# MoE phase: right-side SBUF pools regrouped so that one more fixed-expert weight chunk is loaded ahead of the expert loop

A Trainium2 kernel in Tile, reviewed for correctness before it was run.

## The reference

~~~python
import jax, jax.numpy as jnp
from jax import lax
import numpy as np
D_MODEL = 2048
BATCH = 1
SEQ = 256
DEPTH = 1
D_MIX = D_MODEL
HEAD_DIM = 128
ATT_HEADS = (D_MIX // 2) // HEAD_DIM
D_ATT = ATT_HEADS * HEAD_DIM
D_RNN = D_MIX - D_ATT
RNN_BLOCKS = 8
RNN_BLOCK = D_RNN // RNN_BLOCKS
CONV_WIDTH = 4
LRU_C = 8.0
Q_BLOCK = 128
COL_Q = 0
COL_K = COL_Q + D_ATT
COL_V = COL_K + D_ATT
COL_F = COL_V + D_ATT
COL_RX = COL_F + ATT_HEADS
COL_RG = COL_RX + D_RNN
D_IN_PROJ = COL_RG + D_RNN
N_GROUPS = 4
EXPERTS_PER_GROUP = 8
N_EXPERTS = N_GROUPS * EXPERTS_PER_GROUP
TOP_K_INNER = 2
D_EXPERT = D_MODEL // 8
D_PLE = 256
FORGET_BIAS_INIT = 2.0
EPS = 1e-6
kernel_name = "hymba_fox_rglru_hmoe_layer"
def rms_norm(x, gain):
    x32 = x.astype(jnp.float32)
    y = x32 * lax.rsqrt(jnp.mean(x32 * x32, axis=-1, keepdims=True) + EPS)
    return (y * gain.astype(jnp.float32)).astype(x.dtype)
def forgetting_attention(q, k, v, log_f):
    b, s, h, dh = q.shape
    nb = s // Q_BLOCK
    scale = dh ** -0.5
    c = jnp.cumsum(log_f, axis=1).transpose(0, 2, 1)
    kh = k.transpose(0, 2, 1, 3)
    vh = v.transpose(0, 2, 1, 3)
    q_blocks = q.transpose(0, 2, 1, 3).reshape(b, h, nb, Q_BLOCK, dh).transpose(2, 0, 1, 3, 4)
    c_blocks = c.reshape(b, h, nb, Q_BLOCK).transpose(2, 0, 1, 3)
    k_pos = jnp.arange(s, dtype=jnp.int32)
    starts = jnp.arange(nb, dtype=jnp.int32) * Q_BLOCK
    def one_block(args):
        qb, cb, start = args
        logits = jnp.einsum('bhqd,bhkd->bhqk', qb, kh,
                            preferred_element_type=jnp.float32) * scale
        logits = logits + cb[..., :, None] - c[:, :, None, :]
        q_pos = start + jnp.arange(Q_BLOCK, dtype=jnp.int32)
        causal = k_pos[None, :] <= q_pos[:, None]
        logits = jnp.where(causal, logits, -jnp.inf)
        probs = jax.nn.softmax(logits, axis=-1)
        return jnp.einsum('bhqk,bhkd->bhqd', probs.astype(vh.dtype), vh)
    out = lax.map(one_block, (q_blocks, c_blocks, starts))
    return out.transpose(1, 0, 3, 2, 4).reshape(b, s, h * dh)
def causal_depthwise_conv(x, w, bias):
    y = lax.conv_general_dilated(
        x, w[:, None, :].astype(x.dtype), window_strides=(1,),
        padding=[(CONV_WIDTH - 1, 0)],
        dimension_numbers=('NWC', 'WIO', 'NWC'),
        feature_group_count=x.shape[-1])
    return y + bias
def rg_lru(x, w_a, b_a, w_i, b_i, lam):
    b, s, d = x.shape
    xb = x.reshape(b, s, RNN_BLOCKS, RNN_BLOCK)
    r = jax.nn.sigmoid(jnp.einsum('bsni,nij->bsnj', xb, w_a).reshape(b, s, d) + b_a)
    i = jax.nn.sigmoid(jnp.einsum('bsni,nij->bsnj', xb, w_i).reshape(b, s, d) + b_i)
    log_a = -LRU_C * r.astype(jnp.float32) * jax.nn.softplus(-lam.astype(jnp.float32))
    a = jnp.exp(log_a)
    u = jnp.sqrt(-jnp.expm1(2.0 * log_a)) * (i * x).astype(jnp.float32)
    def combine(left, right):
        a1, b1 = left
        a2, b2 = right
        return a1 * a2, a2 * b1 + b2
    _, h = lax.associative_scan(combine, (a, u), axis=1)
    return h.astype(x.dtype)
def hierarchical_moe(hn, w_router_group, w_router_expert, w_gate, w_up, w_down):
    b, s, d = hn.shape
    t = hn.reshape(b * s, d)
    g_probs = jax.nn.softmax(jnp.dot(t, w_router_group, preferred_element_type=jnp.float32), axis=-1)
    g_w, g_idx = lax.top_k(g_probs, 1)
    e_logits = jnp.dot(t, w_router_expert, preferred_element_type=jnp.float32)
    e_logits = e_logits.reshape(-1, N_GROUPS, EXPERTS_PER_GROUP)
    e_in_group = jnp.take_along_axis(e_logits, g_idx[:, :, None], axis=1)[:, 0]
    top_l, top_i = lax.top_k(e_in_group, TOP_K_INNER)
    weights = jax.nn.softmax(top_l, axis=-1) * g_w
    ids = g_idx * EXPERTS_PER_GROUP + top_i
    comb = jnp.sum(jax.nn.one_hot(ids, N_EXPERTS, dtype=jnp.float32) * weights[..., None], axis=1)
    out = jnp.zeros((b * s, d), jnp.float32)
    for e in range(N_EXPERTS):
        hid = jax.nn.silu(t @ w_gate[e]) * (t @ w_up[e])
        out = out + (hid @ w_down[e]).astype(jnp.float32) * comb[:, e:e + 1]
    return out.astype(hn.dtype).reshape(b, s, d)
def setup_inputs(seed: int = 0) -> dict:
    key = jax.random.key(seed)
    ks = jax.random.split(key, 32)
    f32 = jnp.float32
    def nrm(k, shape, scale):
        return jax.random.normal(k, shape, f32) * scale
    def gain(k, shape):
        return 1.0 + 0.02 * jax.random.normal(k, shape, f32)
    u = jax.random.uniform(ks[12], (DEPTH, D_RNN), f32, 0.9, 0.999)
    s_lam = u ** (1.0 / LRU_C)
    lru_lambda = jnp.log(s_lam) - jnp.log1p(-s_lam)
    return {
        "x": nrm(ks[0], (BATCH, SEQ, D_MODEL), 1.0),
        "p": nrm(ks[1], (DEPTH, BATCH, SEQ, D_PLE), 1.0),
        "mix_norm": gain(ks[2], (DEPTH, D_MODEL)),
        "w_in": nrm(ks[3], (DEPTH, D_MODEL, D_IN_PROJ), D_MODEL ** -0.5),
        "b_forget": FORGET_BIAS_INIT + 0.1 * jax.random.normal(ks[4], (DEPTH, ATT_HEADS), f32),
        "q_norm": gain(ks[5], (DEPTH, HEAD_DIM)),
        "k_norm": gain(ks[6], (DEPTH, HEAD_DIM)),
        "conv_w": nrm(ks[7], (DEPTH, CONV_WIDTH, D_RNN), CONV_WIDTH ** -0.5),
        "conv_b": nrm(ks[8], (DEPTH, D_RNN), 0.02),
        "w_rec_gate": nrm(ks[9], (DEPTH, RNN_BLOCKS, RNN_BLOCK, RNN_BLOCK), RNN_BLOCK ** -0.5),
        "b_rec_gate": nrm(ks[10], (DEPTH, D_RNN), 0.02),
        "w_in_gate": nrm(ks[11], (DEPTH, RNN_BLOCKS, RNN_BLOCK, RNN_BLOCK), RNN_BLOCK ** -0.5),
        "b_in_gate": nrm(ks[13], (DEPTH, D_RNN), 0.02),
        "lru_lambda": lru_lambda,
        "w_out": nrm(ks[14], (DEPTH, D_MIX, D_MODEL), D_MIX ** -0.5),
        "ffn_norm": gain(ks[15], (DEPTH, D_MODEL)),
        "w_router_group": nrm(ks[16], (DEPTH, D_MODEL, N_GROUPS), D_MODEL ** -0.5),
        "w_router_expert": nrm(ks[17], (DEPTH, D_MODEL, N_EXPERTS), D_MODEL ** -0.5),
        "w_expert_gate": nrm(ks[18], (DEPTH, N_EXPERTS, D_MODEL, D_EXPERT), D_MODEL ** -0.5),
        "w_expert_up": nrm(ks[19], (DEPTH, N_EXPERTS, D_MODEL, D_EXPERT), D_MODEL ** -0.5),
        "w_expert_down": nrm(ks[20], (DEPTH, N_EXPERTS, D_EXPERT, D_MODEL), D_EXPERT ** -0.5),
        "ple_norm": gain(ks[21], (DEPTH, D_MODEL)),
        "w_ple_gate": nrm(ks[22], (DEPTH, D_MODEL, D_MODEL), D_MODEL ** -0.5),
        "w_ple_up": nrm(ks[23], (DEPTH, D_PLE, D_MODEL), D_PLE ** -0.5),
    }
def reference(x, p, mix_norm, w_in, b_forget, q_norm, k_norm, conv_w, conv_b,
              w_rec_gate, b_rec_gate, w_in_gate, b_in_gate, lru_lambda, w_out,
              ffn_norm, w_router_group, w_router_expert, w_expert_gate,
              w_expert_up, w_expert_down, ple_norm, w_ple_gate, w_ple_up):
    h = x
    b, s, _ = x.shape
    for i in range(DEPTH):
        hn = rms_norm(h, mix_norm[i])
        proj = hn @ w_in[i]
        q = rms_norm(proj[..., COL_Q:COL_K].reshape(b, s, ATT_HEADS, HEAD_DIM), q_norm[i])
        k = rms_norm(proj[..., COL_K:COL_V].reshape(b, s, ATT_HEADS, HEAD_DIM), k_norm[i])
        v = proj[..., COL_V:COL_F].reshape(b, s, ATT_HEADS, HEAD_DIM)
        log_f = jax.nn.log_sigmoid((proj[..., COL_F:COL_RX] + b_forget[i]).astype(jnp.float32))
        att_out = forgetting_attention(q, k, v, log_f)
        rx = causal_depthwise_conv(proj[..., COL_RX:COL_RG], conv_w[i], conv_b[i])
        rnn = rg_lru(rx, w_rec_gate[i], b_rec_gate[i], w_in_gate[i], b_in_gate[i], lru_lambda[i])
        rnn_out = jax.nn.gelu(proj[..., COL_RG:D_IN_PROJ], approximate=True) * rnn
        h = h + jnp.concatenate([att_out, rnn_out], axis=-1) @ w_out[i]
        hn = rms_norm(h, ffn_norm[i])
        h = h + hierarchical_moe(hn, w_router_group[i], w_router_expert[i],
                                 w_expert_gate[i], w_expert_up[i], w_expert_down[i])
        gate = jax.nn.sigmoid(rms_norm(h, ple_norm[i]) @ w_ple_gate[i])
        h = h + gate * (p[i] @ w_ple_up[i])
    return h
_drawn_inputs = setup_inputs
def setup_inputs(seed=0):
    import zlib
    import numpy as np
    out = dict(_drawn_inputs(seed))
    spreads = {}
    factors = {'mix_norm': 3.762,
     'q_norm': 6.427,
     'k_norm': 6.849,
     'b_rec_gate': 8.0,
     'b_in_gate': 8.0,
     'ffn_norm': 2.916,
     'ple_norm': 8.0}
    for name, (base, spread) in spreads.items():
        noise = np.random.default_rng([zlib.crc32(name.encode()), seed]).standard_normal(out[name].shape)
        drawn = base * np.exp(spread * noise) if base else spread * noise
        out[name] = __import__('jax').numpy.asarray(drawn.astype(out[name].dtype))
    for name, factor in factors.items():
        out[name] = (out[name] * factor).astype(out[name].dtype)
    return out
~~~

## The kernel before

This version passed the check below.

Parts that the change does not touch are left out, as marked.

~~~python
from collections import deque
from contextlib import ExitStack
import concourse.bass as bass
import concourse.tile as tile
from concourse import bass_utils, mybir
from concourse.bass import ds, ts
from concourse.masks import make_identity
from concourse._compat import with_exitstack
F32 = mybir.dt.float32
F32R = mybir.dt.float32r
BF16 = mybir.dt.bfloat16
I32 = mybir.dt.int32
U32 = mybir.dt.uint32
AF = mybir.ActivationFunctionType
ALU = mybir.AluOpType
AX = mybir.AxisListType
PSUM = bass.MemoryType.PSUM
P = 128
S = 256
D = 2048
KT = D // P
NH = 8
DH = 128
NE = 32
CAP = 64
EPS = 1e-6
RING = 6
RING2 = 4
RING3 = 7
NEG = 1e30
WARM = 12
LIGHT = 32
HEAVY = 4
BLOCKS = ((0, 512), (512, 512), (1024, 512), (1536, 512))
FIXED = 8
ROUNDS = tuple((LIGHT, tuple(range(j, j + 4))) for j in range(0, FIXED, 4)) + tuple(
    (CAP, (j, j + 1)) for j in range(FIXED, FIXED + HEAVY, 2)) + tuple(
    (LIGHT, tuple(range(j, j + 4))) for j in range(FIXED + HEAVY, NE, 4))
QUADS = tuple(range(FIXED // 4))
PAIRED = tuple(range(len(QUADS), len(QUADS) + HEAVY // 2))
EARLY = 4
FRONT = [8 * g + k for g in range(4) for k in range(FIXED // 4)]
EXPERTS = FRONT + [e for e in range(NE) if e not in FRONT]
# ... lines 44 to 57 left out
def hymba_layer_kernel(ctx, tc, x, xT, gains, w_in, w_f, rnn_v, w_gates, qk_g, b_f, w_out,
# ... lines 59 to 61 left out
    const = ctx.enter_context(tc.tile_pool(name="const", bufs=1))
    ring = ctx.enter_context(tc.tile_pool(name="ring", bufs=RING))
    psum1 = ExitStack()
    acc = psum1.enter_context(tc.tile_pool(name="acc", bufs=4, space=PSUM))
    tps = psum1.enter_context(tc.tile_pool(name="tps", bufs=4, space=PSUM))
    slots = deque([ring] * RING)
    def slot():
        pool = slots.popleft()
        slots.append(pool)
        return pool.tile([P, 2048], F32, tag="w", name="wchunk")
# ... lines 72 to 75 left out
    def bank(pool, tag):
        return pool.tile([P, 512], F32, tag=tag, name=tag)
    gain_sb = const.tile([P, 3, KT], F32, name="gain_sb")
    nc.scalar.dma_start(gain_sb, gains)
    rnnv = const.tile([P, 8, 8], F32, name="rnnv")
    nc.scalar.dma_start(rnnv, rnn_v)
    qkg = const.tile([P, 2], F32, name="qkg")
    nc.scalar.dma_start(qkg, qk_g)
    bf_sb = const.tile([96, 1], F32, name="bf_sb")
    nc.scalar.dma_start(bf_sb, b_f)
    h = const.tile([P, 2, D], F32, name="h")
# ... lines 87 to 89 left out
    prep = ctx.enter_context(tc.tile_pool(name="prep", bufs=4, side="right"))
    rx_pool = phase1.enter_context(tc.tile_pool(name="mixp", bufs=1, side="right"))
    xstack = ExitStack()
    xpool = xstack.enter_context(tc.tile_pool(name="xpool", bufs=1))
    w1 = ExitStack()
    wk = w1.enter_context(tc.tile_pool(name="wk", bufs=1, side="right"))
    xh = [xpool.tile([P, 4, S], F32R, name=f"xh{c}") for c in range(4)]
    xl = [xpool.tile([P, 4, S], F32R, name=f"xl{c}") for c in range(4)]
# ... lines 98 to 115 left out
    mh = rx_pool.tile([P, KT, S], F32R, name="mh")
    ml = rx_pool.tile([P, KT, S], F32R, name="ml")
    ident = const.tile([P, P], F32, name="ident")
    make_identity(nc, ident)
    ones = const.tile([P, P], F32, name="ones")
    nc.vector.memset(ones, 1.0)
    copied = const.tile([P, 1], F32, name="copied")
# ... lines 123 to 127 left out
    tri = const.tile([P, P], F32, name="tri")
    nc.gpsimd.memset(tri, 0.0)
    nc.gpsimd.affine_select(tri, tri, [[-1, P]], ALU.is_ge, NEG, base=0, channel_multiplier=1)
    mhalf = const.tile([P, 16], F32, name="mhalf")
    nc.gpsimd.memset(mhalf, -0.5)
    wg = wk.tile([P, 2, 8, P], F32, name="wg")
# ... lines 134 to 136 left out
    WB = 12
    rstd = const.tile([P, 2], F32, name="rstd")
    rbc = wk.tile([P, S], F32, name="rbc")
    def load_x():
        for tb in range(2):
            nc.sync.dma_start(h[:, tb, :], x[tb * P:(tb + 1) * P, :])
        ss = wk.tile([P, 2], F32, name="ss")
        for tb in range(2):
            junk = wk.tile([P, D], BF16, tag="v", name="junk", bufs=2)
# ... lines 146 to 148 left out
        for tb in range(2):
            dg = wk.tile([P, P], F32, tag="w2", name="dg", bufs=WB)
# ... lines 151 to 153 left out
    def split_unit(raw):
        uh = prep.tile([P, 512], F32R, tag="uh", name="uh")
        ul = prep.tile([P, 512], F32R, tag="ul", name="ul")
# ... lines 157 to 160 left out
    def proj_chT(nb, mid=None):
        ps = [bank(acc, "acc") for _ in range(2)]
        for kc in range(4):
            if kc == 3 and mid is not None:
                mid()
            if nb == 0 and kc < 3:
                w = slot()
                split_x(kc, w)
            else:
                if nb == 0:
                    split_x(kc)
                w = chunk(w_in[nb, kc])
            for j in range(4):
# ... lines 174 to 176 left out
                for blk in range(4):
                    o = ps[blk // 2][:, (blk % 2) * S:(blk % 2 + 1) * S]
                    cs = slice(blk * P, (blk + 1) * P)
                    first = kt == 0 and blk % 2 == 0
                    last = kt == KT - 1 and blk % 2 == 1
                    nc.tensor.matmul(o, uh[:, cs], a, start=first, stop=False)
                    nc.tensor.matmul(o, uh[:, cs], b, start=False, stop=False)
                    nc.tensor.matmul(o, ul[:, cs], a, start=False, stop=last)
        return ps
    def proj_tok(nb):
# ... lines 187 to 199 left out
    sp8 = wk.tile([P, 2, 8], F32, name="sp8")
    def rnn_const():
        lam = rnnv[:, 7, :]
        e = wk.tile([P, 8], F32, name="sp_e")
        nc.scalar.activation(e, lam, AF.Abs)
        nc.scalar.activation(e, e, AF.Exp, scale=-1.0)
        l1 = wk.tile([P, 8], F32, name="sp_l")
        log1p_exp_neg(nc, lambda nm: wk.tile([P, 8], F32, name=nm), l1, e)
        m = wk.tile([P, 8], F32, name="sp_m")
# ... lines 209 to 212 left out
    def w2(nm):
        return wk.tile([P, 2, S], F32, tag="w2", name=nm, bufs=WB)
    def rnn_half(n0, px, pg):
        rb = rbc[:, None, :].to_broadcast([P, 2, S])
        zs, ys = [], []
        for j in range(2):
            rxp = wk.tile([P, 2, S + 4], F32, tag="rxp", name="rxp", bufs=2)
# ... lines 220 to 224 left out
            for b in range(2):
# ... lines 226 to 228 left out
                for k in (2, 1, 0):
                    nc.vector.scalar_tensor_tensor(y[:, b, :], rxp[:, b, k + 1:k + 1 + S], rnnv[:, k, n:n + 1],
                                                   y[:, b, :], ALU.mult, ALU.add)
            zs.append(z)
            ys.append(y)
        for z in zs:
            nc.scalar.activation(z, z, AF.Gelu_apprx_tanh)
        rs, gs, ths, das = [], [], [], []
        for j in range(2):
            r, i = w2("r"), w2("i")
            for q, dst in ((0, r), (1, i)):
# ... lines 240 to 243 left out
                for b in range(2):
                    n = n0 + 2 * j + b
                    nc.scalar.activation(dst[:, b, :], ps[:, b * S:(b + 1) * S], AF.Sigmoid,
                                         bias=rnnv[:, 5 + q, n:n + 1])
            rs.append(r)
            gs.append(i)
        for out_, f, q in ((ths, AF.Tanh, 0), (das, AF.Exp, 1)):
            for j in range(2):
                t = w2("tha")
                for b in range(2):
                    n = n0 + 2 * j + b
                    nc.scalar.activation(t[:, b, :], rs[j][:, b, :], f, scale=sp8[:, q, n:n + 1])
                out_.append(t)
        for j in range(2):
            r, i, th, a = rs[j], gs[j], ths[j], das[j]
# ... lines 259 to 273 left out
    cT = wk.tile([P, 2, NH], F32, name="cT")
    c3 = wk.tile([96, S], BF16, name="c3")
    sel = wk.tile([96, NH, P], BF16, name="sel")
    def forget():
        wfr = wk.tile([P, KT, NH], F32, tag="w2", name="wfr", bufs=WB)
        nc.scalar.dma_start(wfr, w_f)
        wf = wk.tile([P, KT, 2, NH], F32R, tag="w2", name="wf", bufs=WB)
        nc.scalar.activation(wf[:, :, 0, :], wfr, AF.Copy)
        nc.vector.tensor_tensor(wf[:, :, 1, :], wfr, wf[:, :, 0, :].bitcast(F32), ALU.subtract)
        fold8 = wk.tile([16, NH], F32, name="fold8")
        nc.vector.tensor_tensor(fold8, ident[0:16, 0:NH], ident[0:16, NH:16], ALU.add)
        sel8 = wk.tile([96, NH], F32, name="sel8")
# ... lines 286 to 288 left out
        for kt in range(KT):
            for k, t in enumerate(X(kt)):
                nc.tensor.matmul(ps[0:16, :S], wf[:, kt, :, :].rearrange("p a b -> p (a b)"), t,
                                 start=kt + k == 0, stop=kt + k == KT)
        fs = wk.tile([16, S], F32, tag="w2", name="fs", bufs=WB)
        nc.vector.tensor_tensor(fs, ps[0:16, :S], rbc[0:16, :], ALU.mult)
        fw = wk.tile([16, 12, NH], F32, tag="w2", name="fw", bufs=WB)
# ... lines 296 to 299 left out
        z, e, l1, c_sb = [wk.tile([96, S], F32, tag="w2", name=nm, bufs=WB) for nm in ("fz", "fe", "fl", "c_sb")]
# ... lines 301 to 303 left out
        log1p_exp_neg(nc, lambda nm: wk.tile([96, S], F32, tag="w2", name=nm, bufs=WB), l1, e)
# ... lines 305 to 318 left out
    gqk = wk.tile([P, 1], F32, name="gqk")
    def normed(ps, nm):
        ss = wk.tile([P, 2, 4], F32, tag="qss", name="qss", bufs=2)
        for tb in range(2):
            for hh in range(4):
                jk = wk.tile([P, P], BF16, tag="jk", name="jk", bufs=2)
                nc.scalar.activation(jk, ps[tb][:, hh * P:(hh + 1) * P], AF.Square, scale=rstd[:, tb:tb + 1],
                                     accum_out=ss[:, tb, hh:hh + 1])
        sc = wk.tile([P, 2, 4], F32, tag="qsc", name="qsc", bufs=2)
# ... lines 328 to 330 left out
        for hh in range(4):
            o = wk.tile([P, 2, P], F32, tag="qkn", name=nm, bufs=8)
            for tb in range(2):
                nc.vector.tensor_scalar(o[:, tb, :], ps[tb][:, hh * P:(hh + 1) * P], sc[:, tb, hh:hh + 1], None, ALU.mult)
            outs.append(o)
        return outs
    def evac_v(ps):
        v = wk.tile([P, 2, 512], F32, tag="v", name="v", bufs=2)
# ... lines 339 to 341 left out
    def attention(hd, qn, kn, v):
# ... lines 343 to 348 left out
        qkT = wk.tile([P, 4, P], F32, tag="qkT", name="qkT", bufs=2)
# ... lines 350 to 353 left out
        csm = wk.tile([P, 3, P], F32, tag="csm", name="csm", bufs=2)
# ... lines 355 to 361 left out
        pr = wk.tile([P, 3, P], F32, tag="pr", name="pr", bufs=2)
# ... lines 363 to 365 left out
        mx = wk.tile([P, 6], F32, tag="mx", name="mx", bufs=2)
# ... lines 367 to 376 left out
        pT = wk.tile([P, 3 * P], F32, tag="pT", name="pT", bufs=2)
# ... lines 378 to 395 left out
    for g in range(2):
        qn = normed(proj_tok(4 + 3 * g), "qn")
        kn = normed(proj_tok(5 + 3 * g), "kn")
        v = evac_v(proj_tok(6 + 3 * g))
        half.append((qn, kn, v))
        if g == 0:
            for hd in range(4):
# ... lines 403 to 423 left out
    const2 = ctx.enter_context(tc.tile_pool(name="const2", bufs=1, reuse_waits="tile"))
    rank_bc = const2.tile([P, 2, NE], F32, name="rank_bc")
    row0 = const2.tile([P, NE], F32, name="row0")
    first_at = const2.tile([P, FIXED], F32, name="first_at")
    pos23 = const2.tile([P, 2, 2], F32, name="pos23")
    ku = const2.tile([P, NE], F32, name="ku")
    slot_id = const2.tile([P, len(ROUNDS)], F32, name="slot_id")
    dest = const2.tile([P, 2, 2], F32, name="dest")
    ids = const2.tile([P, NE], I32, name="ids")
    starts = const2.tile([P, NE], I32, name="starts")
    wr = const2.tile([P, 2, 2, 2], F32, name="wr")
    scat8 = const2.tile([P, S], F32R, name="scat8")
    cap_t = rnnv.rearrange("p a b -> p (a b)").rearrange("p (a e) -> p a e", a=2)
    overn = const2.tile([P, 1], I32, name="overn")
    off = const2.tile([P, NE], F32, name="off")
    iota = const2.tile([P, P], F32, name="iota")
    pos01 = const2.tile([P, 2, 2], F32, name="pos01")
    ring2 = ctx.enter_context(tc.tile_pool(name="ring2", bufs=RING2, reuse_waits="tile"))
# ... lines 442 to 446 left out
    w1.close()
    r3 = ExitStack()
    ring3 = r3.enter_context(tc.tile_pool(name="ring3", bufs=RING3, reuse_waits="tile"))
    slots.extend([ring3] * RING3)
    rt = phase1.enter_context(tc.tile_pool(name="rt", bufs=1, side="right", reuse_waits="tile"))
    wrt = rt.tile([P, KT, 36], F32, name="wrt")
    nc.scalar.dma_start(wrt, w_rt)
    nc.gpsimd.iota(iota, [[1, P]], base=0, channel_multiplier=0, allow_small_or_imprecise_dtypes=True)
    nc.gpsimd.iota(slot_id, [[P, len(ROUNDS)]], base=0, channel_multiplier=1, allow_small_or_imprecise_dtypes=True)
    nc.gpsimd.iota(ku, [[512, NE]], base=0, channel_multiplier=0, allow_small_or_imprecise_dtypes=True)
    grp = rt.tile([P, 4, 8], F32, name="grp")
# ... lines 458 to 462 left out
    lower = rt.tile([P, P], BF16, name="lower")
    nc.gpsimd.memset(lower, 1.0)
    nc.gpsimd.affine_select(lower, lower, [[1, P]], ALU.is_gt, 0.0, base=0, channel_multiplier=-1)
    ones_bf = rt.tile([P, P], BF16, name="ones_bf")
    nc.gpsimd.memset(ones_bf, 1.0)
    fold = rt.tile([P, 36], F32, name="fold")
    nc.vector.tensor_tensor(fold, ident[:, 0:36], ident[:, 64:100], ALU.add)
    lgs = rt.tile([P, S], F32, name="lgs")
    nc.gpsimd.memset(lgs, 0.0)
    ss2 = rt.tile([P, 2, 4], F32, name="ss2")
    w_out_steps(0, ps0, range(8))
    w_out_evac(0, ps0)
    def router_chunk(n, lg):
        hT = rt.tile([P, 4, S], F32, tag="hT", name="hT", bufs=2)
        for a in range(2):
# ... lines 478 to 482 left out
            for b in range(2):
                kt = 4 * n + 2 * a + b
                g = gain_sb[:, 1, kt:kt + 1]
                if b == 0:
                    nc.scalar.activation(hT[:, 2 * a + b, :], ps[:, b * S:(b + 1) * S], AF.Copy, scale=g)
                else:
                    nc.vector.tensor_scalar(hT[:, 2 * a + b, :], ps[:, b * S:(b + 1) * S], g, None, ALU.mult)
        for j in range(4):
# ... lines 491 to 493 left out
        for tb in range(2):
            jk = rt.tile([P, 512], BF16, tag="rjk", name="rjk", bufs=2)
# ... lines 496 to 526 left out
    def split_h(n):
        for tb in range(2):
            a = prep.tile([P, 512], F32R, tag="uh", name="hh")
            b = prep.tile([P, 512], F32R, tag="ul", name="hl")
            hs = h[:, tb, n * 512:(n + 1) * 512]
            nc.scalar.activation(a, hs, AF.Copy)
            nc.gpsimd.tensor_tensor(b, hs, a.bitcast(F32), ALU.subtract)
            hsplit.append((a, b))
    rstd2 = const2.tile([P, 2], F32, name="rstd2")
    nc.vector.tensor_reduce(rstd2, ss2, AX.X, ALU.add)
# ... lines 537 to 549 left out
    g8 = const2.tile([P, 2, 8], F32, name="g8")
    nc.gpsimd.memset(g8, -NEG)
    e32 = rt.tile([P, 2, NE], F32, name="e32")
    oh = const2.tile([P, 2, 2, NE], F32, name="oh")
    asg = const2.tile([P, 2, NE], BF16, name="asg")
    mg = const2.tile([P, 2, 8], F32, name="mg")
    me = const2.tile([P, 2, 8], F32, name="me")
    ig = rt.tile([P, 2, 8], U32, name="ig")
    ie = rt.tile([P, 2, 8], U32, name="ie")
    fi = const2.tile([P, 1], F32, name="fi")
    gm = const2.tile([P, 2, NE], F32, name="gm")
    gn = const2.tile([P, 2, NE], F32, name="gn")
    wt = const2.tile([P, 2, 8], F32, name="wt")
# ... lines 563 to 584 left out
    pos = rt.tile([P, 2, FIXED], F32, name="pos")
# ... lines 586 to 589 left out
    pj = rt.tile([P, 2, 2, FIXED], F32, name="pj")
    nc.vector.tensor_tensor(pj, oh[:, :, :, 0:FIXED], pos[:, :, None, :].to_broadcast([P, 2, 2, FIXED]), ALU.mult)
    nc.vector.tensor_reduce(pos01, pj, AX.X, ALU.add)
    skey = const2.tile([P, 3, NE], F32, name="skey")
    rks = const2.tile([P, 2, NE], F32, name="rks")
    cns = const2.tile([P, NE], F32, name="cns")
# ... lines 596 to 651 left out
    def by_count():
# ... lines 653 to 655 left out
        cmp = srt.tile(wide, BF16, tag="cmp", name="cmp")
# ... lines 657 to 679 left out
        over = srt.tile(wide, BF16, tag="cmp", name="over")[:, 0:4, :]
# ... lines 681 to 684 left out
    def scatter_map():
        slots.remove(ring3)
        held = ring3.tile([P, 8, S], F32R, tag="w", name="held")
        scat.extend(held[:, k, :] for k in range(8))
        scat.append(scat8)
        pt = bank(p_t, "t")
        for k in range(2):
            for tb in range(2):
                dg = mw.tile([P, P], F32, tag="q", name="dg")
                nc.vector.tensor_scalar(dg, ident, dest[:, tb, k:k + 1], None, ALU.mult)
                nc.tensor.matmul(pt[:, (2 * k + tb) * P:(2 * k + tb + 1) * P], ones, dg, start=True, stop=True)
        rows = srt.tile([P, 2, S], F32, tag="cmp", name="rows")
        nc.vector.tensor_copy(rows.rearrange("p a b -> p (a b)"), pt)
        yield
        for r in range(len(ROUNDS)):
            if r:
                yield
            nc.vector.tensor_scalar(scat[r], rows[:, 0, :], slot_id[:, r:r + 1], None, ALU.is_equal)
            nc.vector.scalar_tensor_tensor(scat[r], rows[:, 1, :], slot_id[:, r:r + 1], scat[r].bitcast(F32),
                                           ALU.is_equal, ALU.add)
    dram = ctx.enter_context(tc.tile_pool(name="dram", bufs=1, space=bass.MemoryType.DRAM))
    h1 = dram.tile([P, 2, D], F32, name="h1")
    nc.scalar.dma_start(h1, h)
    phase1.close()
    psum1.close()
    moe = ExitStack()
    mw = moe.enter_context(tc.tile_pool(name="mw", bufs=2, side="right", reuse_waits="tile"))
    gath = ExitStack()
    xsp = gath.enter_context(tc.tile_pool(name="xsp", bufs=1, side="right", reuse_waits="tile"))
    ahead, gates = {}, []
    sel23 = [xsp.tile([P, 512], F32R, name=f"sel23{tb}") for tb in range(2)]
    def load_fixed(p, g):
        nc.sync.dma_start(ahead[p, g], w_fx[p, g])
    early = [(p, EARLY) for p in range(FIXED // 2)]
    keys = deque((p, g) for g in range(8) for p in range(FIXED // 2) if (p, g) not in early)
    def next_fixed():
        key = keys.popleft()
        ahead[key] = slot()
        load_fixed(*key)
    with tc.tile_pool(name="early", bufs=len(early), side="right", reuse_waits="tile") as pool:
        for key in early:
            ahead[key] = pool.tile([P, 2048], F32, tag="w", name="wchunk")
        for _ in range(len(slots)):
            next_fixed()
        for key in early:
            load_fixed(*key)
    xst = gath.enter_context(tc.tile_pool(name="xst", bufs=1, side="right", reuse_waits="tile"))
    xsT = [xst.tile([P, 2, 512], F32, name=f"xsT{g}") for g in range(8)]
    srt = gath.enter_context(tc.tile_pool(name="srt", bufs=1, side="right", reuse_waits="tile"))
    ohd = srt.tile([P, 2, 2, NE], F32, name="ohd")
    p_s1, p_y, p_o, p_t = [moe.enter_context(tc.tile_pool(name=n, bufs=2, space=PSUM, reuse_waits="tile"))
                           for n in ("p_s1", "p_y", "p_o", "p_t")]
    iota256 = mw.tile([P, S], F32, tag="sg", name="iota256", bufs=1)
    nc.gpsimd.iota(iota256, [[1, S]], base=1, channel_multiplier=0, allow_small_or_imprecise_dtypes=True)
    sel01 = srt.tile([P, 2, S], F32R, tag="cmp", name="sel01")
# ... lines 740 to 747 left out
    def gather(i):
        half, g = divmod(i, 8)
        if half == 0:
            ps = bank(p_t, "t") if g % 2 == 0 else bank(p_o, "o")
            outs = [ps[:, 0:S], ps[:, S:2 * S]]
        else:
            outs = [bank(p_t, "t"), bank(p_o, "o")]
        for j, o in enumerate(outs):
            c = slice(((2 * g + j) % 4) * P, ((2 * g + j) % 4 + 1) * P)
            for tb in range(2):
                a, b = hsplit[2 * (i // 2) + tb]
                sel = sel23[tb] if half else sel01[:, tb, :]
                nc.tensor.matmul(o, a[:, c], sel, start=tb == 0, stop=False)
                nc.tensor.matmul(o, b[:, c], sel, start=False, stop=tb == 1)
        return outs
    def evacuate(i, outs):
        half, g = divmod(i, 8)
        got = []
        for j, o in enumerate(outs):
            gn_ = gain_sb[:, 1, 2 * g + j:2 * g + j + 1]
            to = xsT[g][:, j, :] if half else xsp.tile([P, S], F32, tag="xs", name="xa", bufs=4)
            if j == 0:
                nc.scalar.activation(to, o, AF.Copy, scale=gn_)
            else:
                nc.vector.tensor_scalar(to, o, gn_, None, ALU.mult)
            got.append(to)
        return got
    def engine_of(r):
        return nc.scalar if r == PAIRED[0] else nc.vector
    def offsets(r):
        width, who = ROUNDS[r]
        return [engine_of(r).value_load(starts[0:1, u:u + 1], min_val=0, max_val=512 - width) for u in who]
    def copies(r, g, offs):
        width = ROUNDS[r][0]
        xs = xsp.tile([P, 2, P], F32, tag="xs", name="xs", bufs=4)
        for i, o in enumerate(offs):
            to, src = xs[:, :, i * width:(i + 1) * width], xsT[g][:, :, ds(o, width)]
            if engine_of(r) is nc.scalar:
                nc.scalar.activation(to, src, AF.Copy)
            else:
                nc.vector.tensor_copy(to, src)
        return [xs[:, j, :] for j in range(2)]
    def stage1(r, g, xs, ws, s1):
        width = ROUNDS[r][0]
        for j in range(2):
            kt = 2 * g + j
            for i, w in enumerate(ws):
                nc.tensor.matmul(s1[i * width:(i + 1) * width, :], xs[j][:, i * width:(i + 1) * width],
                                 w[:, j * 512:(j + 1) * 512], start=kt == 0, stop=kt == KT - 1)
    def slot_masks(r):
        masks = []
        for tb in range(2):
            q = mw.tile([P, 2, P], F32, tag="q", name="q")
            d = mw.tile([P, 2], F32, tag="d", name="d")
            nc.gpsimd.tensor_scalar(d, dest[:, tb, :], float(-P * r), None, ALU.add)
            for k in range(2):
                nc.gpsimd.tensor_scalar(q[:, k, :], iota, d[:, k:k + 1], None, ALU.is_equal)
            masks.append(q)
        return masks
    def slot_scalars(masks):
        pt = bank(p_t, "t")
        for tb, q in enumerate(masks):
            for k in range(2):
                nc.tensor.matmul(pt[:, 0:2], q[:, k, :], wr[:, tb, k, :], start=tb + k == 0, stop=tb + k == 2)
        sc = mw.tile([P, 2], F32, tag="sc", name="sc")
        nc.vector.tensor_copy(sc, pt[:, 0:2])
        return sc
    store, scat = [mw.tile([P, S], F32, name="store8", bufs=1)], []
    def hold():
        slots.remove(ring3)
        tile_ = ring3.tile([P, 2048], F32, tag="w", name="store")
        store[:0] = [tile_[:, k * S:(k + 1) * S] for k in range(8)]
    def finish(r, masks):
        s1 = banks.pop(r)
        sc = slot_scalars(masks)
        sg = mw.tile([P, 256], F32, tag="sg", name="sg", bufs=1)
        nc.scalar.activation(sg, s1[:, 0:256], AF.Silu, scale=sc[:, 1:2])
        yield
        hid = mw.tile([P, 256], F32, tag="hid", name="hid", bufs=1)
        nc.vector.scalar_tensor_tensor(hid, s1[:, 256:512], sc[:, 0:1], sg, ALU.mult, ALU.mult)
        pt = bank(p_t, "t")
        for f in range(2):
            nc.tensor.transpose(pt[:, f * P:(f + 1) * P], hid[:, f * P:(f + 1) * P], ident)
        yield
        nc.scalar.activation(store[r], pt[:, :S], AF.Copy)
    def down(r, b):
        c0, cn = BLOCKS[b]
# ... lines 835 to 837 left out
        ws = []
        for i, j in enumerate(who):
            if i % per == 0:
                both = slot()[:, :2 * cn * min(per, len(who))].rearrange("p (i f) -> p i f", f=2 * cn)
            ex = nc.sync.value_load(ids[0:1, j:j + 1], min_val=0, max_val=NE - 1)
            nc.sync.dma_start(both[:, i % per, :], w_dn[b][ds(ex, 1)].rearrange("a p f -> p (a f)"))
            ws.append(both[:, i % per, :].rearrange("p (k f) -> p k f", k=2))
        for f in range(2):
            for i, w in enumerate(ws):
                nc.tensor.matmul(y[i * width:(i + 1) * width, :cn], store[r][:, f * P + i * width:f * P + (i + 1) * width],
                                 w[:, f, :], start=f == 0, stop=f == 1)
        yh = plb.tile([P, 512], F32R, tag="yh", name="yh")[:, :cn]
        yl = plb.tile([P, 512], F32R, tag="yl", name="yl")[:, :cn]
# ... lines 851 to 853 left out
    def scatter(o, p, *parts):
        for i, yy in enumerate(parts):
            for tb in range(2):
                nc.tensor.matmul(o[tb][:, :yy.shape[1]], scat[p][:, tb * P:(tb + 1) * P], yy, start=p + i == 0, stop=p + i == len(ROUNDS))
    held_up = []
    def ple_in():
        held_up.append(srt.tile([P, 2 * S], F32, tag="cmp", name="pTs"))
# ... lines 861 to 863 left out
    def ple_up():
        for n in range(4):
            ps = []
            for tb in range(2):
                ps.append(bank(p_o, "o"))
                for k in range(2):
                    nc.tensor.matmul(ps[tb], held_up[0][:, k * S + tb * P:k * S + (tb + 1) * P], u_of(n, k),
# ... lines 871 to 876 left out
    def s1_bank(r):
        return bank(p_y, "y") if r in PAIRED else bank(p_s1, "s1")
    order.close()
    order.enter_context(tc.manual_schedule(engines={
        mybir.EngineType.SP, mybir.EngineType.PE, mybir.EngineType.DVE, mybir.EngineType.Activation}))
    last = len(ROUNDS) - 1
    banks, offs, who, ws, todo = {}, {}, {}, {}, deque()
    def experts(r):
        return [nc.sync.value_load(ids[0:1, u:u + 1], min_val=0, max_val=NE - 1) for u in ROUNDS[r][1]]
    def weights(r, g):
        if r in QUADS:
            return [ahead[e // 2, g][:, (e % 2) * 1024:(e % 2 + 1) * 1024] for e in ROUNDS[r][1]]
        if g % 2 == 0:
            if g == 0:
                who[r] = experts(r)
            ws[r] = []
            for e in who[r]:
                if r >= last - 3 and len(gates) < 2 and slots[0] is ring2:
                    gates.append(slot())
                    slots.pop()
                    nc.sync.dma_start(gates[-1], w_pu[len(gates) - 1])
                ws[r].append(slot())
                nc.sync.dma_start(ws[r][-1], w_gu[ds(e, 1), g // 2].rearrange("a p f -> p (a f)"))
        return [w[:, (g % 2) * 1024:(g % 2 + 1) * 1024] for w in ws[r]]
# ... lines 901 to 907 left out
    for i in range(16):
# ... lines 909 to 918 left out
        if i < 8:
            for r in QUADS:
                stage1(r, g, [x[:, r * P:(r + 1) * P] for x in now], weights(r, g), banks[r])
            for _ in range(min(len(keys), FIXED // 2)):
                next_fixed()
        else:
            for k, r in enumerate(PAIRED):
                stage1(r, g, now[k], weights(r, g), banks[r])
        if i == 0:
# ... lines 928 to 930 left out
        elif i == 2:
            by_rank_rest()
            select([t[:, 0:S] for t in sel23], pos23)
        elif i == 3:
            nc.vector.tensor_scalar(pos23, pos23, -float(S), None, ALU.add)
            select([t[:, S:2 * S] for t in sel23], pos23)
        elif i == 4:
            for r in PAIRED:
# ... lines 939 to 947 left out
        elif i == 12:
            hold()
            todo.append(finish(0, masks))
        elif i == 14:
            masks = slot_masks(1)
        elif i == 15:
            todo.append(finish(1, masks))
        if i >= 12:
            step()
    first = PAIRED[-1] + 1
    offs[first] = offsets(first)
    parts = scatter_map()
    for r in range(first, last + 1):
        banks[r] = s1_bank(r)
        if r > first:
            todo.append(finish(r - 1, masks))
            masks = None
        for g in range(8):
# ... lines 966 to 969 left out
            elif r == first and g in (2, 5):
                todo.append(finish(PAIRED[g // 4], masks))
                masks = None
            step()
            if r > first and g >= 1:
                next(parts, None)
            if r == last - 2 and g == 5:
                ple_in()
            if r == last - 1:
                next(up, None)
            if r < last and g == 6:
                offs[r + 1] = offsets(r + 1)
            if masks is None and g == {first: 7, first + 1: 4}.get(r, 1):
# ... lines 983 to 985 left out
    for _ in up:
        pass
    todo.append(finish(last, masks))
    step()
    gath.close()
    plb = moe.enter_context(tc.tile_pool(name="plb", bufs=2, side="right", reuse_waits="tile"))
    z = plb.tile([P, 2, D], F32, name="z", bufs=1)
    ss3 = plb.tile([P, 2, len(BLOCKS)], F32, name="ss3", bufs=1)
    rstd3 = plb.tile([P, 2], F32, name="rstd3", bufs=1)
    end = len(BLOCKS) - 1
    def gate_block(b):
        c0, cn = BLOCKS[b]
        th = plb.tile([P, 4, S], F32R, tag="th", name="th")
        tl = plb.tile([P, 4, S], F32R, tag="tl", name="tl")
        for a in range(0, 4, 2):
            ps = bank(p_y, "y") if b == end else bank(p_t, "t")
            for j in range(2):
                kt = c0 // P + a + j
# ... lines 1004 to 1011 left out
        for tb in range(2):
            jk = plb.tile([P, 512], BF16, tag="jk", name="jk", bufs=1)
# ... lines 1014 to 1029 left out
    def gate_step(b, n, t, units, w, mid=None):
        pool, tag = (p_s1, "s1") if n % 2 == 0 else (p_t, "t")
        ps = [bank(pool, tag) for _ in range(2)]
        for a in range(2):
            for j in range(2 * a, 2 * a + 2):
# ... lines 1035 to 1041 left out
        for tb in range(2):
            zz = z[:, tb, n * 512:(n + 1) * 512]
            if b == 0:
                nc.scalar.activation(zz, ps[tb], AF.Copy)
            else:
                nc.vector.tensor_tensor(zz, zz, ps[tb], ALU.add)
        yield
    def slot_split(w):
        pair = []
        for _ in range(2):
            lent.append(slots.popleft())
            pair.append(lent[-1].tile([P, 4, 512], F32R, tag="w", name="half"))
        for j in range(4):
# ... lines 1055 to 1063 left out
    warm = plb.tile([P, 2], F32, name="warm", bufs=1)
    t, split, lent = None, {}, []
    ready = down(0, 0)
    for b in range(end + 1):
        o = [bank(p_o, "o") for _ in range(2)]
        for r in range(1, len(ROUNDS)):
            n = r // 2 - 1 if b > 0 and r % 2 == 0 else None
            if n is not None:
                w = gate_chunk(b - 1, n)
# ... lines 1073 to 1110 left out
    for n in range(4):
        pool, tag = ((p_s1, "s1"), (p_t, "t"), (p_y, "y"), (p_o, "o"))[n]
        for tb in range(2):
            for c0, cn in (((0, 512),) if (n, tb) != (3, 1) else ((0, 256), (256, 256))):
                ps = bank(pool, tag) if c0 == 0 else bank(p_s1, "s1")
                for j in range(4):
                    gate_mm(ps, t, tb, j, split[n][j], j == 0, j == 3, slice(c0, c0 + cn))
# ... lines 1118 to 1129 left out
    def overflow():
        st = ExitStack()
        p_s1, p_y, p_o, p_t = [st.enter_context(tc.tile_pool(name=n, bufs=2, space=PSUM, reuse_waits="tile"))
                               for n in ("q_s1", "q_y", "q_o", "q_t")]
        mw = st.enter_context(tc.tile_pool(name="ov", bufs=2, side="right", reuse_waits="tile"))
        hd1 = mw.tile([P, 2, D], F32, name="hd1", bufs=1)
        nc.sync.dma_start(hd1, h1)
        vals = mw.tile([P, 2, 128], F32, tag="ow", name="vals")
        caps = cap_t[:, 0, :]
        for k, pat in enumerate(([[0, 4], [1, NE]], [[CAP, 4], [0, NE]])):
            nc.gpsimd.iota(vals[:, k, :], pat, base=0, channel_multiplier=0, allow_small_or_imprecise_dtypes=True)
        first = vals[:, 1, :].rearrange("p (a e) -> p a e", a=4)
        nc.vector.tensor_tensor(first, first, caps[:, None, :].to_broadcast([P, 4, NE]), ALU.add)
        inc = mw.tile([P, 4, 128], F32, tag="q", name="inc")
# ... lines 1144 to 1147 left out
        lst = mw.tile([P, 2, 16], F32, tag="lst", name="lst", bufs=1)
        lsti = mw.tile([P, 2, 16], I32, tag="lsti", name="lsti", bufs=1)
# ... lines 1150 to 1156 left out
        with tc.For_i(0, nov, 1) as i:
# ... lines 1158 to 1161 left out
            rc = mw.tile([P, 8], F32, tag="orc", name="orc", bufs=1)
# ... lines 1163 to 1167 left out
            q = mw.tile([P, 2, CAP], F32, tag="q", name="oq")
            for tb in range(2):
                nc.vector.tensor_scalar(q[:, tb, :], iota[:, :CAP], rc[:, 2 + tb:3 + tb], None, ALU.is_equal)
            xs = mw.tile([P, KT, CAP], F32, tag="oxs", name="oxs", bufs=1)
# ... lines 1172 to 1179 left out
            sc = mw.tile([P, 3], F32, tag="sc", name="osc")
# ... lines 1181 to 1185 left out
            sT = mw.tile([P, S], F32R, tag="sT", name="osT")
            nc.scalar.activation(sT[:CAP, :], pt[:CAP, :S], AF.Copy)
            s1 = bank(p_s1, "s1")
            for c in range(8):
                w = mw.tile([P, 2, 512], F32, tag="ow", name="ow")
# ... lines 1191 to 1195 left out
            sg = mw.tile([P, 256], F32, tag="sg", name="osg")
            nc.scalar.activation(sg[:CAP, :], s1[:CAP, 0:256], AF.Silu, scale=sc[:CAP, 1:2])
            hid = mw.tile([P, 256], F32, tag="hid", name="ohid")
            nc.vector.scalar_tensor_tensor(hid[:CAP, :], s1[:CAP, 256:512], sc[:CAP, 2:3], sg[:CAP, :], ALU.mult, ALU.mult)
            pt = bank(p_t, "t")
            for f in range(2):
                nc.tensor.transpose(pt[:, f * CAP:(f + 1) * CAP], hid[:CAP, f * P:(f + 1) * P], ident[:CAP, :CAP])
            hidT = mw.tile([P, 2, CAP], F32, tag="hidT", name="ohidT")
            nc.vector.tensor_copy(hidT.rearrange("p a b -> p (a b)"), pt[:, :2 * CAP])
            for b, (c0, cn) in enumerate(BLOCKS):
                w = mw.tile([P, 2, 512], F32, tag="ow", name="owd")[:, :, :cn]
# ... lines 1207 to 1210 left out
                yh = mw.tile([P, 512], F32R, tag="yh", name="oyh")[:, :cn]
                yl = mw.tile([P, 512], F32R, tag="yl", name="oyl")[:, :cn]
# ... lines 1213 to 1222 left out
    def ple_phase():
        st = ExitStack()
        ple = st.enter_context(tc.tile_pool(name="ple", bufs=1, side="right", reuse_waits="tile"))
        p_a = st.enter_context(tc.tile_pool(name="p_a", bufs=4, space=PSUM, reuse_waits="tile"))
        p_b = st.enter_context(tc.tile_pool(name="p_b", bufs=4, space=PSUM, reuse_waits="tile"))
        ss3 = ple.tile([P, 2, 4], F32, name="ss3")
        th = ple.tile([P, KT, S], F32R, name="th")
        tl = ple.tile([P, KT, S], F32R, name="tl")
# ... lines 1231 to 1243 left out
        for n in range(4):
            for tb in range(2):
                jk = ple.tile([P, 512], BF16, tag="pjk", name="pjk", bufs=1)
                nc.scalar.activation(jk, h[:, tb, n * 512:(n + 1) * 512], AF.Square, accum_out=ss3[:, tb, n:n + 1])
        rstd3 = ple.tile([P, 2], F32, name="rstd3")
        nc.vector.tensor_reduce(rstd3, ss3, AX.X, ALU.add)
        rsqrt_mean(rstd3, rstd3, 2, D)
        for n in range(4):
            ps = [bank(p_a, "a") for _ in range(2)]
            for b, (c0, cn) in enumerate(BLOCKS):
                w = slot()[:, :4 * cn]
                nc.sync.dma_start(w, w_pg[b][n])
# ... lines 1256 to 1263 left out
            for tb in range(2):
                cs = slice(n * 512, (n + 1) * 512)
                sg = ple.tile([P, 512], F32, tag="psg", name="psg", bufs=2)
                nc.scalar.activation(sg, ps[tb], AF.Sigmoid, scale=rstd3[:, tb:tb + 1])
                nc.vector.tensor_tensor(sg, sg, u_of(n, tb), ALU.mult)
                nc.vector.tensor_tensor(sg, sg, h[:, tb, cs], ALU.add)
                (nc.sync if n == 3 else nc.scalar).dma_start(out[tb * P:(tb + 1) * P, cs], sg)
        st.close()
    nov = nc.values_load(overn[0:1, 0:1], min_val=0, max_val=14)
    order.close()
    with tc.If(nov > 0):
        overflow()
        ple_phase()
def lay_out(i):
    import numpy as np
    c = np.ascontiguousarray
    x = i["x"][0]
# ... lines 1281 to 1283 left out
    for b in (0, 2, 1, 3):
        blocks.append(rnn[:, b * 512:(b + 1) * 512])
    for b in (0, 2, 4, 1, 3, 5):
        blocks.append(att[:, b * 512:(b + 1) * 512])
    win = np.stack(blocks).reshape(10, 4, 4, P, 512).transpose(0, 1, 3, 2, 4).reshape(10, 4, P, 2048)
    pk = lambda v: v.reshape(-1, P).T
# ... lines 1290 to 1301 left out
    return {
# ... lines 1303 to 1310 left out
        "b_f": c(np.tile(i["b_forget"][0], 12)[:, None]),
# ... lines 1312 to 1316 left out
        "w_pu": c(i["w_ple_up"][0].reshape(2, P, 2, 2, 512).transpose(2, 1, 3, 0, 4).reshape(2, P, 2048)),
        **{f"w_dn{b}": c(dn[..., c0:c0 + cn].reshape(NE, P, 2 * cn)) for b, (c0, cn) in enumerate(BLOCKS)},
        **{f"w_pg{b}": c(pg[:, :, c0 // P:(c0 + cn) // P].reshape(4, P, 4 * cn)) for b, (c0, cn) in enumerate(BLOCKS)},
    }
def kernel(**inputs):
    import numpy as _np
    import concourse.bacc as _bacc
    from concourse.bass_utils import run_bass_kernel_spmd as _run
    arrays = lay_out({k: _np.asarray(v) for k, v in inputs.items()})
    nc = _bacc.Bacc("TRN2", target_bir_lowering=False, num_devices=1, dynamic_dma_scratch_size=1024)
    args = [
        nc.dram_tensor(k, a.shape, mybir.dt.from_np(a.dtype), kind="ExternalInput").ap()
        for k, a in arrays.items()
    ]
    args.append(nc.dram_tensor("out", (S, D), F32, kind="ExternalOutput").ap())
    with tile.TileContext(nc) as tc:
        hymba_layer_kernel(tc, *args)
    r = _run(nc, [arrays], core_ids=[0])
    return _np.asarray(r.results[0]["out"]).reshape(1, S, D)
~~~

## The change

The change finds room to load a fifth fixed-expert chunk, `(3, 1)`, outside the ring before the expert loop starts. Tiles that are first needed after trip 1 (`sel23`, the slot masks, `hid`) move out of `mw` and `xsp` into a new 8 KiB pool `fin`. `fin` opens where the one-slot pool `early0` stood, just as `xst` already opens over the other four early chunks. The last round's `hid` and `store8` move to `plb`, so they no longer hold space during the gather phase.

~~~diff
--- before.py
+++ after.py
@@ -689,9 +689,9 @@
         scat.append(scat8)
         pt = bank(p_t, "t")
         for k in range(2):
             for tb in range(2):
-                dg = mw.tile([P, P], F32, tag="q", name="dg")
+                dg = fin.tile([P, P], F32, tag="q", name="dg", bufs=2)
                 nc.vector.tensor_scalar(dg, ident, dest[:, tb, k:k + 1], None, ALU.mult)
                 nc.tensor.matmul(pt[:, (2 * k + tb) * P:(2 * k + tb + 1) * P], ones, dg, start=True, stop=True)
         rows = srt.tile([P, 2, S], F32, tag="cmp", name="rows")
         nc.vector.tensor_copy(rows.rearrange("p a b -> p (a b)"), pt)
@@ -711,24 +711,29 @@
     mw = moe.enter_context(tc.tile_pool(name="mw", bufs=2, side="right", reuse_waits="tile"))
     gath = ExitStack()
     xsp = gath.enter_context(tc.tile_pool(name="xsp", bufs=1, side="right", reuse_waits="tile"))
     ahead, gates = {}, []
-    sel23 = [xsp.tile([P, 512], F32R, name=f"sel23{tb}") for tb in range(2)]
     def load_fixed(p, g):
         nc.sync.dma_start(ahead[p, g], w_fx[p, g])
-    early = [(p, EARLY) for p in range(FIXED // 2)]
+    first_early = (3, 1)
+    early = [first_early] + [(p, EARLY) for p in range(FIXED // 2)]
     keys = deque((p, g) for g in range(8) for p in range(FIXED // 2) if (p, g) not in early)
     def next_fixed():
         key = keys.popleft()
         ahead[key] = slot()
         load_fixed(*key)
-    with tc.tile_pool(name="early", bufs=len(early), side="right", reuse_waits="tile") as pool:
-        for key in early:
-            ahead[key] = pool.tile([P, 2048], F32, tag="w", name="wchunk")
+    with ExitStack() as held_early:
+        for i, some in enumerate((early[:1], early[1:])):
+            pool = held_early.enter_context(tc.tile_pool(name=f"early{i}", bufs=len(some), side="right", reuse_waits="tile"))
+            for key in some:
+                ahead[key] = pool.tile([P, 2048], F32, tag="w", name="wchunk")
         for _ in range(len(slots)):
             next_fixed()
         for key in early:
             load_fixed(*key)
+    fin = gath.enter_context(tc.tile_pool(name="fin", bufs=1, side="right", reuse_waits="tile"))
+    sel23 = [fin.tile([P, 512], F32R, name=f"sel23{tb}") for tb in range(2)]
+    fin.tile([P, 256], F32, name="spare")
     xst = gath.enter_context(tc.tile_pool(name="xst", bufs=1, side="right", reuse_waits="tile"))
     xsT = [xst.tile([P, 2, 512], F32, name=f"xsT{g}") for g in range(8)]
     srt = gath.enter_context(tc.tile_pool(name="srt", bufs=1, side="right", reuse_waits="tile"))
     ohd = srt.tile([P, 2, 2, NE], F32, name="ohd")
@@ -796,9 +801,9 @@
                                  w[:, j * 512:(j + 1) * 512], start=kt == 0, stop=kt == KT - 1)
     def slot_masks(r):
         masks = []
         for tb in range(2):
-            q = mw.tile([P, 2, P], F32, tag="q", name="q")
+            q = fin.tile([P, 2, P], F32, tag="q", name="q", bufs=2)
             d = mw.tile([P, 2], F32, tag="d", name="d")
             nc.gpsimd.tensor_scalar(d, dest[:, tb, :], float(-P * r), None, ALU.add)
             for k in range(2):
                 nc.gpsimd.tensor_scalar(q[:, k, :], iota, d[:, k:k + 1], None, ALU.is_equal)
@@ -811,9 +816,9 @@
                 nc.tensor.matmul(pt[:, 0:2], q[:, k, :], wr[:, tb, k, :], start=tb + k == 0, stop=tb + k == 2)
         sc = mw.tile([P, 2], F32, tag="sc", name="sc")
         nc.vector.tensor_copy(sc, pt[:, 0:2])
         return sc
-    store, scat = [mw.tile([P, S], F32, name="store8", bufs=1)], []
+    store, scat = [], []
     def hold():
         slots.remove(ring3)
         tile_ = ring3.tile([P, 2048], F32, tag="w", name="store")
         store[:0] = [tile_[:, k * S:(k + 1) * S] for k in range(8)]
@@ -822,9 +827,9 @@
         sc = slot_scalars(masks)
         sg = mw.tile([P, 256], F32, tag="sg", name="sg", bufs=1)
         nc.scalar.activation(sg, s1[:, 0:256], AF.Silu, scale=sc[:, 1:2])
         yield
-        hid = mw.tile([P, 256], F32, tag="hid", name="hid", bufs=1)
+        hid = (plb if r == last else fin).tile([P, 256], F32, tag="hid", name="hid", bufs=1)
         nc.vector.scalar_tensor_tensor(hid, s1[:, 256:512], sc[:, 0:1], sg, ALU.mult, ALU.mult)
         pt = bank(p_t, "t")
         for f in range(2):
             nc.tensor.transpose(pt[:, f * P:(f + 1) * P], hid[:, f * P:(f + 1) * P], ident)
@@ -988,8 +993,9 @@
     todo.append(finish(last, masks))
     step()
     gath.close()
     plb = moe.enter_context(tc.tile_pool(name="plb", bufs=2, side="right", reuse_waits="tile"))
+    store.append(plb.tile([P, S], F32, name="store8", bufs=1))
     z = plb.tile([P, 2, D], F32, name="z", bufs=1)
     ss3 = plb.tile([P, 2, len(BLOCKS)], F32, name="ss3", bufs=1)
     rstd3 = plb.tile([P, 2], F32, name="rstd3", bufs=1)
     end = len(BLOCKS) - 1
~~~

## The check

The check is the build for the chip, then a run in the instruction-level simulator with its race detector on. The run must end, and the outputs must be finite and agree with the reference within bounds. The ways it can end:

A. it passes
B. a data race: two accesses to the same memory (SBUF, PSUM or DRAM) that nothing orders, a PSUM bank conflict among them
C. a semaphore race: a wait that different increments can meet, or an increment or clear that is not ordered with a wait and can change what the wait sees
D. deadlock or hang: instructions wait on each other for ever, whether the build finds the cycle, the simulator stops, or the run times out
E. NaN or inf turns up in an output or on the way
F. wrong values: finite, but they differ from the reference by more than the check allows
G. a read of memory that was never written or still holds another tile's data, or an access out of bounds
H. the build refuses the kernel: no space, an operand or instruction that the hardware rules do not allow, or a check of the builder such as low-precision accumulation
I. the chip stops the program with an error

## The review, before the run

**Space.** Sizes are per partition.
- Before: `mw` held q 2 KiB, store8 1, sg 1 and hid 1, which is 5 KiB plus the tiny `d` and `sc`. `xsp` held sel23 4 and xs 4, and early/xst took 32. The sum is 45 KiB, with `srt` above it.
- After: `mw` 1, `xsp` 4, `fin` 4+1+2+1 = 8 (the unused `spare` is the 1), `xst` 32. The sum is again 45 KiB, and `srt` keeps its base.
- `early0` (8) plus `early1` (32) covers exactly `fin` plus `xst`.
- After `gath.close()`, `mw` is 4 KiB smaller and `plb` 2 KiB larger.

**`fin` over `early0`.** Chunk `(3, 1)` is written by `load_fixed` on SP and read by PE in `stage1(1, 1, …)` at trip i=1.
- The first `fin` write is `select(...)` into `sel23` at `i == 2`, later in the code than that read.
- Masks, `hid` and `dg` come later still.
- With `reuse_waits="tile"` each first write still waits for the release of the chunk beneath it. `xst` over the old `early` pool already relied on this, including readers traced after the pool closed.
- GpSimd is outside the manual schedule, but its `q` writes carry the same wait.

**`early0` over phase 1.** It probably lands on `mh`, whose `w_out` readers all precede it in the code. The old `early` and `xsp` already sat on such bytes.

**Ring slots, the doubtful count.** Taking 6+4+7 = 17 slots, `keys` now has 27 entries.
- The first 17 loads are g0 (0–3), g1 (4–6), g2 (7–10), g3 (11–14) and two of g5.
- Trip 0 issues loads 17–20 over slots 0–3, which that trip has consumed.
- Trip 1 issues 21–24. Load 24 reuses the slot of load 7, which is `(0, 2)` and is read only at trip 2. Before the change, trip 1 reused exactly the four g1 slots.
- SP therefore stalls at load 24 until PE finishes `stage1` of trip 2. That work needs loads 7–10, issued before the loop, and gathers from `sel01`. The visible code gives PE nothing to await from a later SP instruction.
- Trip 2 issues 25 and 26 over two g2 slots already read. All ten remaining keys are loaded and there is no cycle.

**Rotation shifted by one.** `slots[0] is ring2` may match at another load, but rounds 5 and 6 make 32 loads over about 15 slots. Both gate tiles therefore exist before `next(up)` in round 7. `hold()` and `scatter_map` each remove one entry and claim one slot. When `store` is first written at i=14, only that trip's four chunks have readers still to come, and ring3 has seven slots.

**`finish(last)`.**
- The single `step()` before `gath.close()` runs to the first `yield`, so PE's reads of the masks in `fin` are traced there.
- Earlier generators take three steps each, so `todo` was empty (round 7's runs at g=0, 1, 2).
- `hid` is taken at the next step, after `plb` is bound. Readers of the gather tiles beneath it all come earlier in the code.

**`store` indices.** `hold()` inserts entries 0–7 before `finish(0)` reaches its store write. `store.append(...)` supplies index 8 before the third part of `finish(last)` runs. `down` still sees nine entries.

**Tag `q`.** Two buffers, as before. The four `dg` tiles come after `finish(first)` has consumed its masks at g=0 of round first+1, and before the new masks at g=4.

**Other checks.** dtypes, shapes, matmul flags and PSUM pools are unchanged. Every weight chunk keeps its `(p, g)` key, so numerics should be the same. `overflow()` binds its own `mw`.

**Least trust.** First is `fin.tile([P, 256], F32, name="spare")`, which is never accessed: the builder must tolerate a tile with no accessors. Second is load 24's forward wait. Hidden lines that still take `mw` tag `q` would cost 2 KiB.

Chances: A 80%, B 3%, C 1%, D 6%, E 1%, F 2%, G 2%, H 5%, I 0%.

Forecast: A

## The result

The version passed the check. It also gave the right result on a Trainium2 chip.

## Which parts matter

Each of these was run through the same check:

- the change without its part at lines 693 to 693 (from `dg = mw.tile([P, P], F32, tag="q", name="dg")`) of the kernel before: was refused by the build ("ValueError: Not enough space for pool "srt" with 2.5 kb per partition, max_allocated=0 in MemoryType.SB. There was 1.78125 kb per partition left /   Pool allocated at kernel.py:738 /   line 1339, in kernel: hymba_layer_kernel(tc, *args)")
- the change without its part at lines 826 to 992 (from `hid = mw.tile([P, 256], F32, tag="hid", name="hid", bufs=1)`) of the kernel before: was refused by the build ("IndexError: list index out of range /   line 1338, in kernel: hymba_layer_kernel(tc, *args) /   line 1086, in hymba_layer_kernel: step()")

## Why

The full version passes. The two runs with a part left out settle the space budget and the ninth `store` entry. The orderings below are read from the code.

**Space.** `mw` loses the tag `q` (two 1 KiB slots), `store8` (1 KiB) and `hid` (1 KiB). `fin` takes two `sel23` tiles (4 KiB), `q` (2), `hid` (1) and `spare` (1), which makes 8 KiB, the size of one chunk in `early0`.

With `dg` left in `mw`, `mw` keeps a tag `q` of two 512-byte slots. `fin` does not shrink, because its `q` slots are sized by the 1 KiB masks. That is 1 KiB more. The build refused `srt`, which needs 2.5 KiB with 1.78125 left. If everything else counts the same, the full version has 2.78125 KiB there, a margin of 0.28125 KiB. A single 512-byte tile left behind in two slots is therefore enough to fail.

**The ninth store entry.** There are nine rounds, and `last` is 8. `store, scat = [], []` starts empty, and `hold()` puts in entries 0 to 7. Entry 8 comes only from `store.append(plb.tile([P, S], F32, name="store8", bufs=1))`. In the run that left out this line together with the new `hid` line, the build stopped in `step()` with an index error. This fits `store[r]` in the third part of `finish(last)`. The tile was moved to a pool that opens late, and `finish(last)` reaches its use later still.

**`fin` over `early0`.** Chunk `(3, 1)` belongs to round 1, whose experts 4 to 7 use pairs 2 and 3. PE reads it in trip 1 of the gather loop. The first visible write to `fin` is `select([t[:, 0:S] for t in sel23], pos23)` at `elif i == 2:`, later in code order. The pool is opened with `reuse_waits="tile"`, under which, as read here, that write still waits for the chunk's readers.

A chunk read in a later trip could have made that write, if `select` runs on DVE, wait for PE work which itself needs later DVE evacuations. That variant was not run, and lines left out would decide it.

**Ring rotation.** `early` holds five keys, so `keys` has 27. The count of 17 slots rests partly on lines left out.
- The preload then takes loads 0 to 16. Load 7 is `(0, 2)`.
- Load 24, issued in trip 1, needs that slot. Its reader on PE is in trip 2, later in code order than the load.
- SP waits there. PE's trip 2 needs g=2 chunks loaded before the loop and asks for no load after 24, so the wait ends.

**Tag `q`.** Masks and `dg` moved together and keep two buffers. In each trip `step()` stands before `next(parts, None)`, and the first advance of `parts` is at g=1 of round `first + 1`. The old masks are read at g=0. The next masks come at g=4, from `{first: 7, first + 1: 4}`.

**Late `hid`.** The one `step()` before `gath.close()` stops `finish(last)` at its first `yield`. `hid` is taken afterwards, from `plb`. What happens with `fin` in its place was not run.

**Not settled.** No run isolates `spare`, `reuse_waits="tile"` on `fin`, or the choice of `(3, 1)`. The pass does show that the builder accepts a tile nobody touches. What lay under `early0` in phase 1 is not shown.

## On a chip

The version also gave the right result on a Trainium2 chip, but nothing shown says how many runs that was or whether the extra early load saved time. The reused chunk and ring slots rely on waits for the last readers and on waits for complete loads: the Trainium skill's page "DMA: Bandwidth & Descriptors" says that only the full semaphore increment means all data has landed. A simulator pass alone leaves open how those waits fare under real DMA timing.

## The review in hindsight

The forecast was right. Two steps decided it: the sum "again 45 KiB, and `srt` keeps its base", and the ordering of `(3, 1)` read at trip 1 before `select(...)` at `i == 2`. The run without the `dg` part agrees with the sum, since 1 KiB more in `mw` left `srt` short. The run without the later part agrees with "`store.append(...)` supplies index 8 before the third part of `finish(last)` runs".

The review compared totals before and after, which sufficed because the earlier version had built with the same sum, but it did not ask how tight the budget was. It warned that hidden lines still taking `mw` tag `q` "would cost 2 KiB". It did not say that the visible `dg` tile alone, at 1 KiB for two slots, had to move. It checked `dg` for slot rotation and for order, not for space.

Its first place of least trust, the untouched `spare` tile, proved harmless. Its second, load 24's wait on a later trip, was counted through and held.

## What to carry to other kernels

When a tag moves to another pool, find every user of it, check that the new pool is open when that user takes its tile, and count the slots of any user that stays: one small tile left behind keeps its slots in the old pool, and here 1 KiB was enough for the build to refuse. Add up bytes per partition for all pools open at once, each tag at its largest tile times its buffers.

When a tile in a list moves to a pool that opens later, check that its list position is filled before the first use by index. Here the missing entry stopped the build.
